# A change to a kernel

A Trainium2 kernel in raw Bass. Each change is traced through the code before it is run; then its result is given, and at the end why.

## The inputs

From the reference program:

~~~python
D_MODEL = 1024
BATCH = 1
SEQ = 512
DEPTH = 2
CHUNK = 64
N_A_LAYERS = DEPTH // 2
N_B_LAYERS = DEPTH - N_A_LAYERS
SSM_EXPAND = 2
D_INNER = SSM_EXPAND * D_MODEL
SSM_HEAD_DIM = 64
SSM_HEADS = D_INNER // SSM_HEAD_DIM
SSM_GROUPS = 8
SSM_HEADS_PER_GROUP = SSM_HEADS // SSM_GROUPS
D_STATE = 128
D_CONV = 4
CONV_DIM = D_INNER + 2 * SSM_GROUPS * D_STATE
D_IN_PROJ = 2 * D_INNER + 2 * SSM_GROUPS * D_STATE + SSM_HEADS
DT_MIN = 1e-3
DT_MAX = 1e-1
SB_HEADS = 16
SB_HEAD_DIM = D_MODEL // SB_HEADS
SB_WIDTH = SB_HEADS * SB_HEAD_DIM
Q_BLOCK = 128
D_FF = 4 * D_MODEL
DEEPNORM_ALPHA = (2 * DEPTH) ** 0.25
DEEPNORM_BETA = (8 * DEPTH) ** -0.25
LN_EPS = 1e-5
RMS_EPS = 1e-5
DEPTH_2 = 1
HEAD_DIM = 64
RWKV_HEADS = 8
RWKV_WIDTH = RWKV_HEADS * HEAD_DIM
ATT_HEADS = 8
ATT_WIDTH = ATT_HEADS * HEAD_DIM
IDX_HEADS = 8
IDX_DIM = 64
DECAY_RANK = 64
AAA_RANK = 64
GATE_RANK = 128
MAX_TOPK = 256
ROPE_THETA = 10000.0
D_FF_2 = ((8 * D_MODEL // 3 + 255) // 256) * 256
def setup_inputs(seed=0):
    out = dict(first_inputs(seed))
    for name, value in second_inputs(seed + 1).items():
        if name != "x":
            out[name + "_2"] = value
    return out
def setup_inputs(seed=0):
    import zlib
    import numpy as np
    out = dict(_drawn_inputs(seed))
    spreads = {}
    factors = {'ssm_conv_b': 2.854, 'k_k_2': 46.237, 'k_a_2': 2.833, 'lnx_g_2': 3.516, 'lnx_b_2': 24.234}
    for name, (base, spread) in spreads.items():
        noise = np.random.default_rng([zlib.crc32(name.encode()), seed]).standard_normal(out[name].shape)
        drawn = base * np.exp(spread * noise) if base else spread * noise
        out[name] = __import__('jax').numpy.asarray(drawn.astype(out[name].dtype))
    for name, factor in factors.items():
        out[name] = (out[name] * factor).astype(out[name].dtype)
    return out
~~~

## The kernel

This version passes the check below. Parts that the changes do not touch are left out, as marked.

~~~python
import itertools
import math
from contextlib import ExitStack
import numpy as np
import concourse.bass as bass
from concourse import mybir
F32 = mybir.dt.float32
F32R = mybir.dt.float32r
ALU = mybir.AluOpType
ACT = mybir.ActivationFunctionType
AX_X = mybir.AxisListType.X
P = 128
SEQ = 512
# ... lines 14 to 30 left out
SSM_GROUPS = 8
# ... lines 32 to 45 left out
NHEAD = 8
# ... lines 47 to 61 left out
class Gemm:
    def __init__(self, kit, w, k_tiles, c0, cols, feature, k_from=0, banks=BANKS):
        self.kit, self.feature, self.banks = kit, feature, banks
        self.chunk0, self.tile0, self.phase0 = len(kit.chunks), kit.tiles, kit.phase_tile0
        self.parts = []
# ... lines 67 to 82 left out
    def tensor(self, pe, x, after=None, norm=None):
        kit = self.kit
# ... lines 85 to 100 left out
    def part(self, pe, x, i, tile, n, blocks):
        kit = self.kit
        tiles = n // P if self.feature else NT
        for b, (k0, nk) in enumerate(blocks):
            pe.wait_ge(kit.chunk_split, i + b + 1)
            w = kit.split_ring[(i + b) % SPLIT]
            for m in range(tiles):
                t = tile + m
                if b == 0 and t - self.phase0 >= self.banks:
                    pe.wait_ge(kit.tile_free, t - self.banks + 1)
                out = kit.psum[:, (t - self.phase0) % self.banks, 0:WIDE if self.feature else n]
                for k in range(nk):
                    xk = x(k0 + k)
                    pairs = ((w.high, xk.high), (w.low, xk.high), (w.high, xk.low))
                    for q, (wp, xp) in enumerate(pairs):
                        first = b == 0 and k == 0 and q == 0
                        last = b == len(blocks) - 1 and k == nk - 1 and q == 2
                        if self.feature:
                            mm = pe.matmul(out, wp[:, k, m * P:(m + 1) * P], xp, start=first, stop=last)
                        else:
                            mm = pe.matmul(out, xp[:, m * P:(m + 1) * P], wp[:, k, 0:n], start=first, stop=last)
                if b == len(blocks) - 1:
                    mm.then_inc(kit.tile_ready, 1)
                elif m == tiles - 1:
                    mm.then_inc(kit.part_used, 1)
                yield
# ... lines 127 to 133 left out
        kit = self.kit
# ... lines 135 to 161 left out
    def halves(self, pe, x, n, blocks, norm):
        kit = self.kit
        half = SEQ // 2
        for s in range(2):
            norm.wait_read(pe, 2 * s + 1)
            cols = slice(s * half, (s + 1) * half)
            for b, (k0, nk) in enumerate(blocks):
# ... lines 169 to 172 left out
                for m in range(n // P):
# ... lines 174 to 177 left out
                    for k in range(nk):
                        xk = x(k0 + k)
                        for q, (wp, xp) in enumerate(((w.high, xk.high), (w.low, xk.high), (w.high, xk.low))):
                            first = b == 0 and k == 0 and q == 0
                            last = b == len(blocks) - 1 and k == nk - 1 and q == 2
# ... lines 183 to 198 left out
class Project:
    def __init__(self, kit, w, k_tiles, k_from=0):
        self.kit = kit
# ... lines 202 to 224 left out
        kit = self.kit
# ... lines 226 to 237 left out
    def tensor(self, pe, x, before=None, norm=None):
        kit = self.kit
# ... lines 240 to 251 left out
        for t in range(NT):
            for n in range(2):
                for b, (k0, nk) in enumerate(self.tail):
# ... lines 255 to 261 left out
                    last = b == len(self.tail) - 1
# ... lines 263 to 276 left out
        self.eng, self.sem, self.n = eng, sem, 0
# ... lines 278 to 287 left out
class Kit:
# ... lines 289 to 291 left out
        self.psum = self.tensor_psum("psum", [P, BANKS, WIDE])
# ... lines 293 to 310 left out
    def tensor_sb(self, name, shape, dtype=F32):
        return self.ctx.enter_context(self.nc.sbuf_tensor(name, shape, dtype))
    def split_chunks(self, pool, upto):
        for i in range(self.split_done, min(upto, len(self.chunks))):
            _, _, nk, _, n = self.chunks[i]
# ... lines 316 to 325 left out
    def tensor_psum(self, name, shape):
        return self.ctx.enter_context(self.nc.psum_tensor(name, shape, F32))
# ... lines 328 to 331 left out
    def sem(self, name):
        return self.ctx.enter_context(self.nc.semaphore(name))
# ... lines 334 to 345 left out
class Norm:
    def __init__(self, kit, m, gemm, alpha, mode, eps, gain=None, final=None):
        self.kit, self.m, self.gemm, self.alpha, self.mode, self.gain = kit, m, gemm, alpha, mode, gain
# ... lines 349 to 404 left out
    def inverse(self, dve, step, t, root):
        m = self.m
        dve.wait_ge(self.s_std, self.root0 + self.roots * t + root + 1)
        r, w, ms = m.rstd[:, t:t + 1], m.std[:, t:t + 1], m.ms[:, t:t + 1]
        step(dve.reciprocal(r, w))
        step(dve.tensor_scalar(w, r, r, ms, ALU.mult, ALU.mult))
        step(dve.tensor_scalar(w, w, -0.5, 1.5, ALU.mult, ALU.add))
        step(dve.tensor_scalar(r, r, w, None, ALU.mult))
        return r
    def vector(self, dve):
        m = self.m
        step = self.kit.vector_chain(dve)
# ... lines 417 to 478 left out
    def rows(self, act, gain, bias=None):
        act.dma_start(self.m.rows[:, 0, :], gain.partition_broadcast(P)).then_inc(self.s_rows, 16)
        if bias is not None:
            act.dma_start(self.m.rows[:, 1, :], bias.partition_broadcast(P)).then_inc(self.s_rows, 16)
def project_norm(nc, kit, m, w, k_tiles, x, alpha, tag, gain=None, mode="ln", eps="ln", late=False):
# ... lines 484 to 497 left out
    kit.norm = norm
    return tensor, vector, scalar, gpsimd
def cut_pair_masks(kit, m, pool):
    cut = Chain(pool, m.pair_masks_cut)
# ... lines 502 to 505 left out
        part = m.pair_mask[:, n, :].rearrange("p (q h r) -> p q h r", h=2, r=b)[:, :, half, :]
        lo = 0 if n == 0 else b
        cut(pool.memset(part, 1.0))
        cut(pool.affine_select(out=part, in_=part, compare_op=ALU.is_ge, fill=0.0, base=-lo,
                               pattern=[[-2 * b, P // (2 * b)], [0, b]], channel_multiplier=1))
        cut(pool.affine_select(out=part, in_=part, compare_op=ALU.is_ge, fill=0.0, base=lo + b - 1,
                               pattern=[[2 * b, P // (2 * b)], [0, b]], channel_multiplier=-1))
def mlp(nc, kit, m, w1, w2, tag, mode="ln", eps="ln", gain=None):
# ... lines 514 to 516 left out
    before = kit.norm
# ... lines 518 to 529 left out
    def scalar(act):
        norm.rows(act, *m.ln_rows[tag])
# ... lines 532 to 544 left out
        step = kit.vector_chain(dve)
# ... lines 546 to 559 left out
    kit.norm = norm
# ... lines 561 to 569 left out
def setup(nc, kit, m, a):
# ... lines 571 to 576 left out
    def gpsimd(pool):
        base = Chain(pool, s_base)
        fills = [(m.ident, 0.0), (m.ones, 1.0), (m.upper, 1.0), (m.upper_strict, 1.0),
# ... lines 580 to 585 left out
        cut = Chain(pool, s_sel)
        cut.mark(pool.affine_select(out=m.ident[:, :], in_=m.ident[:, :], compare_op=ALU.not_equal, fill=1.0, base=0,
# ... lines 588 to 590 left out
    def scalar(act):
        for n in range(2 * NT):
            act.wait_ge(s_tr, n + 1)
            t, j = n // 2, n % 2
            act.activation(m.xin.high[:, 4 * j:4 * j + 4, t * P:(t + 1) * P],
                           kit.psum[:, n % 4, :].rearrange("p (q c) -> p q c", q=4), ACT.Copy).then_inc(s_high, 1)
        act.wait_ge(s_tr, 2 * NT + 1)
        nrow = sum(n for _, n in ROWS)
        act.activation(m.par_cols[:, 0, 0:nrow], kit.psum[:, 4, 0:nrow], ACT.Copy)
        act.activation(m.par_cols[:, 1, :], kit.psum[:, 4, P:2 * P], ACT.Copy)
    def tensor(pe):
        pe.wait_ge(s_sel, 1)
        for n in range(2 * NT):
# ... lines 604 to 608 left out
            for q in range(4):
                mm = pe.transpose(kit.psum[:, n % 4, q * P:(q + 1) * P], m.h[:, t, (4 * j + q) * P:(4 * j + q + 1) * P],
                                  m.ident[:, :])
            mm.then_inc(s_tr, 1)
        pe.wait_ge(s_par, 16 * (len(ROWS) + 4))
        nrow = sum(n for _, n in ROWS)
        pe.transpose(kit.psum[:, 4, 0:nrow], m.par_rows[0:nrow, 0, :], m.ident[0:nrow, 0:nrow])
        pe.transpose(kit.psum[:, 4, P:2 * P], m.par_rows[:, 1, :], m.ident[:, :]).then_inc(s_tr, 1)
# ... lines 617 to 625 left out
def more_constants(kit, m, pool):
    cut = Chain(pool, m.constants_cut)
    for t, sign, b in ((m.upper, 1, 0), (m.upper_strict, 1, -1), (m.neg_lower, -1, 0)):
        cut.mark(pool.affine_select(out=t[:, :], in_=t[:, :], compare_op=ALU.is_ge, fill=0.0, base=b,
                                    pattern=[[sign, P]], channel_multiplier=-sign))
    cut(pool.tensor_scalar(m.ident_r, m.ident, 1.0, 0.0, ALU.mult, ALU.add))
# ... lines 632 to 635 left out
def mamba_in(nc, kit, m, a):
# ... lines 637 to 652 left out
    def tensor(pe):
        def turn(j):
            for n in range(4 * j, 4 * j + 4):
# ... lines 656 to 660 left out
                for c in range(NT):
                    mm = pe.transpose(kit.psum[:, BK + n % 2, c * P:(c + 1) * P], tile(n)[:, c * P:(c + 1) * P],
                                      m.ident[:, :])
                mm.then_inc(s_tr, 1)
        g.tensor(pe, m.x_tile, after=lambda j: turn(j - 1) if j >= 1 else None)
# ... lines 666 to 673 left out
    def vector(dve):
        step = kit.vector_chain(dve)
        for n in range(XBC_TILES):
# ... lines 677 to 682 left out
            for d in (1, 2):
                step(dve.scalar_tensor_tensor(out=acc[:, d:], in0=ps[:, :SEQ - d], scalar=w[3 - d], in1=acc[:, d:],
                                              op0=ALU.mult, op1=ALU.add))
            dve.scalar_tensor_tensor(out=acc[:, 3:], in0=ps[:, :SEQ - 3], scalar=w[0], in1=acc[:, 3:],
# ... lines 687 to 695 left out
        step(dve.scalar_tensor_tensor(out=m.dt[:, :, :], in0=m.dt_raw[:, :, :], scalar=0.0, in1=m.dt_abs[:, :, :],
                                      op0=ALU.max, op1=ALU.add))
# ... lines 698 to 705 left out
    def scalar(act):
        def turned(n):
# ... lines 708 to 710 left out
            act.activation(dst, kit.psum[:, BK + n % 2, :].rearrange("p (c d) -> p c d", c=NT), ACT.Copy).then_inc(s_tf, 1)
# ... lines 712 to 716 left out
        act.activation(m.head_rows[:, 1, :], m.head_rows[:, 1, :], ACT.Exp).then_inc(s_exp, 1)
        act.wait_ge(s_abs, 1)
        act.activation(m.dt_abs[:, :, :], m.dt_abs[:, :, :], ACT.Exp, scale=-1.0).then_inc(s_exp, 1)
        act.wait_ge(s_exp, 2)
        act.activation(m.dt_abs[:, :, :], m.dt_abs[:, :, :], ACT.Ln, bias=m.one).then_inc(s_exp, 1)
        act.wait_ge(s_cs, 1)
        cs, end = kit.psum[:, 6, 0:P], kit.psum[:, 7, 0:P]
        act.activation(m.ncs[:, :, :].rearrange("p a b -> p (a b)"), cs, ACT.Copy, scale=-1.0)
        act.activation(m.ecs[:, :, :].rearrange("p a b -> p (a b)"), cs, ACT.Exp)
        act.activation(m.eend[:, :, :].rearrange("p a b -> p (a b)"), end, ACT.Exp).then_inc(s_cr, 1)
        act.wait_ge(s_sum, 1)
        act.activation(m.wend[:, :, :], m.wend[:, :, :], ACT.Exp).then_inc(s_we, 1)
# ... lines 729 to 733 left out
def mamba_scan(nc, kit, m, a):
# ... lines 735 to 741 left out
    STEPS = NT * SSM_GROUPS
    GW = HPG * 64
# ... lines 744 to 747 left out
    def tensor(pe):
        def first(i):
# ... lines 750 to 782 left out
        for i in range(STEPS + 2):
            if i < STEPS:
                first(i)
            if i >= 2:
                second(i - 2)
    def scalar(act):
        for i in range(STEPS):
# ... lines 790 to 793 left out
            for r in range(HPG):
                h = g * HPG + r
                ins = act.activation(m.decay[:, i % 3, r, :], kit.psum[:, 2 + i % 2, r * P:(r + 1) * P], ACT.Exp,
                                     bias=m.ncs[:, c, h:h + 1])
            ins.then_inc(s_e, 1)
    def gpsimd(pool):
# ... lines 800 to 814 left out
        for i in range(STEPS):
            weigh(i)
            skip(i)
    def vector(dve):
# ... lines 819 to 845 left out
        for i in range(STEPS + 1):
            if i < STEPS:
# ... lines 848 to 851 left out
def mamba_gate(nc, kit, m, a):
# ... lines 853 to 860 left out
    GW = D_INNER // SSM_GROUPS
    def tensor(pe):
        g.tensor(pe, m.x_tile)
        for n in range(X_TILES):
# ... lines 865 to 870 left out
            for c in range(NT):
                mm = pe.transpose(kit.psum[:, n % 4, c * P:(c + 1) * P], m.y[:, c, n * P:(n + 1) * P], m.ident[:, :])
            mm.then_inc(s_tr, 1)
    def scalar(act):
        act.dma_start(m.h, a["x"].rearrange("b (t p) d -> (b p) t d", p=P)).then_inc(m.h_landed, 16)
        for n in range(g.count):
# ... lines 877 to 880 left out
            if n % NT == NT - 1:
                j = n // NT
                act.wait_ge(s_ss, j + 1)
                act.activation(m.gstd[:, :, 2 * j:2 * j + 2], m.gss[:, :, 2 * j:2 * j + 2], ACT.Sqrt, bias=m.eps["rms"],
                               scale=1.0 / GW).then_inc(s_std, 1)
        for n in range(X_TILES):
            act.wait_ge(s_tr, n + 1)
            act.activation(m.y_tile(n).high, kit.psum[:, n % 4, :], ACT.Copy, scale=m.col("norm_w", n))\
               .then_inc(s_yhigh, 1)
    def vector(dve):
        step = kit.vector_chain(dve)
        def norm(j):
            dve.wait_ge(s_std, j + 1)
            r = m.gstd[:, :, 2 * j:2 * j + 2]
            step(dve.reciprocal(r, r))
# ... lines 896 to 898 left out
        for n in range(g.count):
# ... lines 900 to 906 left out
            for q in range(2):
                yq = y[:, q * GW:(q + 1) * GW]
                step(dve.tensor_tensor_reduce(out=m.sq_tmp[:, 0:GW], in0=yq, in1=yq, scale=1.0, scalar=0.0,
# ... lines 910 to 921 left out
def sb_project(nc, kit, m, a):
# ... lines 923 to 925 left out
    before = kit.norm
# ... lines 927 to 930 left out
    def scalar(act):
        for g, dst in ((gq, m.qF), (gk, m.kF)):
            for n in range(g.count):
                ps = g.wait_tile(act, n)
                act.activation(dst[:, n, :], ps, ACT.Copy, scale=HD ** -0.5 if g is gq else 1.0)\
                   .then_inc(kit.tile_free, 1)
        for n in range(gv.count):
            ps = gv.wait_tile(act, n)
            act.activation(m.vTok[:, n % NT, (n // NT) * WIDE:(n // NT + 1) * WIDE], ps, ACT.Copy)\
# ... lines 940 to 943 left out
def sb_attend(nc, kit, m, a):
# ... lines 945 to 958 left out
    SPANS = [(2, 896, 384, (2, 3)), (1, 512, 384, (1,)), (0, 0, 512, (0,))]
    NS = len(SPANS)
    def bank(h, b, q=None):
        n, c = BANK[b]
        c += (0 if q is None else q - b * P)
        return kit.psum[:, 3 * (h % 2) + n, c:BANK[b][1] + SEQ - b * P]
    def packed(buf, h, b, q=None):
        c = START[b] + (0 if q is None else q - b * P)
        return buf[:, h % 2, c:START[b] + SEQ - b * P]
    def own_queries(buf, h, n):
        _, c, w, blocks = SPANS[n]
# ... lines 970 to 972 left out
    def later(h, b, q=None):
        c = {1: 0, 0: 2 * P}[b]
        return m.later[:, h % 2, c + (0 if q is None else q - (b + 1) * P):c + SEQ - (b + 1) * P]
    def rows(h):
        return slice((h % 2) * 64, (h % 2) * 64 + 64)
    def tensor(pe):
        def logits(h):
            for n, (_, _, _, blocks) in enumerate(SPANS):
                if h >= 2:
                    pe.wait_ge(s_w, NS * (h - 2) + n + 1)
                for b in blocks:
                    mm = pe.matmul(bank(h, b), m.kF[rows(h), h // 2, b * P:(b + 1) * P], m.qF[rows(h), h // 2, b * P:],
                                   start=(b != 3), stop=True, skip_group_check=True)
                mm.then_inc(s_z, 1)
        def exponents(h):
            for n, (_, _, _, blocks) in enumerate(SPANS):
                pe.wait_ge(s_lo, NS * h + n + 1)
                for b in blocks:
# ... lines 991 to 995 left out
                    elif b < 2:
# ... lines 997 to 1000 left out
        def out(h):
            if h >= 2:
                pe.wait_ge(s_of, h - 1)
            o = kit.psum[rows(h), 6 + h % 2, :]
# ... lines 1005 to 1017 left out
    def scalar(act):
        act.preload_act_table_set("natural_log_exp_and_others")
        def ln(h):
            for n, (bk, c, w, _) in enumerate(SPANS):
# ... lines 1022 to 1028 left out
            act.activation(t, t, ACT.Exp, scale=-1.0).then_inc(s_exp, 1)
            act.wait_ge(s_exp, h + 1)
            act.activation(t, t, ACT.Ln, bias=m.one).then_inc(s_ln, 1)
        ln(0)
        for h in range(SB_HEADS + 1):
            if h + 1 < SB_HEADS:
                ln(h + 1)
            if h < SB_HEADS:
                if h >= 2:
                    act.wait_ge(s_o, h - 1)
                for n, (bk, c, w, _) in enumerate(SPANS):
                    act.wait_ge(s_x, NS * h + n + 1)
                    act.activation(m.wt[:, h % 2, c:c + w], kit.psum[:, 3 * (h % 2) + bk, 0:w], ACT.Exp)\
                       .then_inc(s_w, 1)
            if h >= 1:
                act.wait_ge(s_o, h)
                act.activation(m.xin.high[rows(h - 1), (h - 1) // 2, :], kit.psum[rows(h - 1), 6 + (h - 1) % 2, :], ACT.Copy)\
                   .then_inc(s_oh, 1)
    def vector(dve):
        step = kit.vector_chain(dve)
        def softplus(h):
            dve.wait_ge(s_ln, h + 1)
            for n, (bk, c, w, _) in enumerate(SPANS):
# ... lines 1052 to 1061 left out
        def low(h):
            dve.wait_ge(s_oh, h + 1)
            dve.tensor_tensor(m.xin.low[rows(h), h // 2, :], kit.psum[rows(h), 6 + h % 2, :],
                              m.xin.high[rows(h), h // 2, :].bitcast(F32), ALU.subtract).then_inc(s_of, 1)
# ... lines 1066 to 1098 left out
        mm = pe.matmul(kit.psum[:, bank, n:n + 2], m.sqF[:, t, c * P:(c + 1) * P],
                       m.halves.rearrange("p (g d) -> p g d", g=2)[:, :, 0], start=True, stop=True)
    return mm
def spread_heads(kit, m, pe, bank, t):
    for c in range(NT):
        n = 2 * (NT * t + c)
        for g in range(2):
            mm = pe.matmul(kit.psum[g * 64:g * 64 + 64, bank, c * P:(c + 1) * P],
                           m.by_head[:, n + g:n + g + 1].broadcast_to([P, 64]), m.ident[:, :], start=True, stop=True)
    return mm
def second_front(nc, kit, m, a):
# ... lines 1110 to 1112 left out
    gl = Gemm(kit, w_in, KD, 12 * P, 2 * P, True, banks=NT)
    gk = Gemm(kit, w_in, KD, 4 * P, RW, True, banks=NT)
    gr = Gemm(kit, w_in, KD, 0, RW, True, banks=NT)
    gv = Gemm(kit, w_in, KD, 8 * P, RW, True, banks=NT)
    before = kit.norm
    WIDE_ROWS = [12, 13, 4, 5, 6, 7, 0, 1, 2, 3, 8, 9, 10, 11]
# ... lines 1119 to 1124 stand in the diff
    s_rot = kit.sem("index_rotated")
    s_tr = kit.sem("index_transposed")
    s_tf = kit.sem("index_transpose_read")
    s_ix = kit.sem("index_products_ready")
    s_relu = kit.sem("index_relu_ready")
    s_acc = kit.sem("index_terms_added")
    s_fut = kit.sem("future_filled")
    s_rq = kit.sem("queries_keys_rotated")
    s_qt = kit.sem("queries_keys_transposed")
    s_qf = kit.sem("queries_keys_read")
    s_sh = kit.sem("shift_own_part_ready")
    s_lg = kit.sem("logits_ready")
# ... lines 1137 to 1142 stand in the diff
    s_o = kit.sem("sparse_out_ready")
    s_yc = kit.sem("sparse_out_copied")
    s_up = kit.sem("lora_weights_landed")
    s_lin = kit.sem("lora_inputs_ready")
    s_lo = kit.sem("lora_products_ready")
# ... lines 1148 to 1157 left out
    def block(t):
        return slice(t * P, (t + 1) * P)
# ... lines 1160 to 1164 left out
    def bias(t):
        at = t * (t + 1) // 2 * P
        return m.bias_r[:, at:at + (t + 1) * P]
    def pair(p):
        t, hp = p // NHP, p % NHP
        return t, hp, (t + 1) * P
    def landed(p):
        if p < 0 or p >= PAIRS or p % 8 < 6:
            return []
        n = 2 + 4 * (p // 8) + 2 * (p % 8 - 6)
        return [n, n + 1]
    def tensor(pe):
        qkv = ga.stream(pe, m.x_tile)
        wide = itertools.chain(*(g.stream(pe, m.x_tile) for g in (gl, gk, gr, gv)))
        def go_on(stream, n):
            for _ in range(n):
                next(stream)
        def turn_index(t):
            pe.wait_ge(s_rot, t + 1)
            for j in range(2):
# ... lines 1185 to 1188 left out
                if j == 0:
                    for q in range(4):
                        mm = pe.transpose(kit.psum[:, bank, q * P:(q + 1) * P], m.idxTok[:, t, q * P:(q + 1) * P],
                                          m.ident[:, :])
                else:
                    for s in range(2):
                        mm = pe.matmul(kit.psum[half(s), bank, s * P:(s + 1) * P], m.idxTok[:, t, ATT:ATT + HD],
                                       m.ident[:, :], start=True, stop=True)
                mm.then_inc(s_tr, 1)
        def index_pair(p):
            t, hp, n = pair(p)
# ... lines 1200 to 1203 left out
            for s in range(2):
                pe.matmul(kit.psum[:, 4 + (2 * p + s) % 4, 0:n], m.idxF[half(s), hp, block(t)], m.kidx[half(s), 0:n],
                          start=True, stop=True).then_inc(s_ix, 1)
        def turn_qk(t):
            if t == 0:
                pe.wait_ge(s_relu, STEPS)
            pe.wait_ge(s_rq, t + 1)
            for j in range(2):
# ... lines 1212 to 1214 left out
                for q in range(4):
                    k = 4 * j + q
                    mm = pe.transpose(kit.psum[:, 4 + n % 4, q * P:(q + 1) * P], m.qkTok[:, t, k * P:(k + 1) * P],
                                      m.ident[:, :])
                mm.then_inc(s_qt, 1)
        def logits(p):
            t, hp, n = pair(p)
# ... lines 1222 to 1225 left out
            for s in range(2):
                pe.matmul(kit.psum[:, 4 + s, 0:n], m.attq[half(s), hp, block(t)], m.attk[half(s), hp, 0:n],
# ... lines 1228 to 1230 left out
            for s in range(2):
                pe.matmul(kit.psum[:, 4 + s, 0:n], m.ident_r[:, :], bias(t), start=False, stop=True).then_inc(s_lg, 1)
        def turn(i):
            t = pair(i // 2)[0]
            pe.wait_ge(s_sc, i + 1)
# ... lines 1236 to 1242 stand in the diff
            pe.wait_ge(s_tc, 2 * p + 2)
            if p >= 1:
                pe.wait_ge(s_yc, p)
            for b in range(t + 1):
                for s in range(2):
                    mm = pe.matmul(kit.psum[half(s), 7, 0:P], m.vT[:, b, (2 * hp + s) * 64:(2 * hp + s + 1) * 64],
                                   m.probT[:, s, block(b)], start=(b == 0), stop=(b == t), skip_group_check=True)
# ... lines 1250 to 1256 left out
        for p in range(PAIRS):
# ... lines 1258 to 1263 left out
        for p in range(PAIRS + 2):
            if p < PAIRS:
# ... lines 1266 to 1269 left out
            if 1 <= p <= PAIRS:
                turn(2 * p - 2)
            go_on(wide, 1)
            if 1 <= p <= PAIRS:
# ... lines 1274 to 1276 left out
        pe.wait_ge(s_yc, PAIRS)
        for t in range(NHP):
            if t >= 2:
                pe.wait_ge(s_act, 2 * t - 2)
            for s in range(2):
                pe.matmul(kit.psum[:, 4 + (2 * t + s) % 4, :], m.up_w[half(s), block(t)], m.rwF[half(s), 12, :],
# ... lines 1283 to 1293 left out
    def scalar(act):
        act.dma_start(m.rope[:, :, :], a["rope"].rearrange("(t p) c -> p t c", p=P)).then_inc(s_cs, 16)
        def take(g, n):
            j, t, w = n // NT, n % NT, g.parts[n // NT][0]
# ... lines 1298 to 1300 left out
            act.activation(dst, ps[:, 0:w], ACT.Copy).then_inc(kit.tile_free, 1)
        def copy_index(t):
            act.wait_ge(s_tr, 2 * t + 1)
            ps = kit.psum[:, 4 + (2 * t) % 4, :]
            act.activation(m.idxF[:, :, block(t)], ps.rearrange("p (q c) -> p q c", q=4), ACT.Copy).then_inc(s_tf, 1)
            act.wait_ge(s_tr, 2 * t + 2)
            ps = kit.psum[:, 4 + (2 * t + 1) % 4, :]
            act.activation(m.kidx[0:64, block(t)], ps[0:64, 0:P], ACT.Copy)
            act.activation(m.kidx[64:P, block(t)], ps[64:P, P:2 * P], ACT.Copy).then_inc(s_tf, 1)
        def relu(i):
            n = pair(i // 2)[2]
# ... lines 1312 to 1315 left out
        def copy_qk(t):
            for j in range(2):
# ... lines 1318 to 1320 left out
                if j == 0:
                    act.activation(m.attq[:, :, block(t)], ps, ACT.Copy, scale=HD ** -0.5).then_inc(s_qf, 1)
                else:
                    act.activation(m.attk[:, :, block(t)], ps, ACT.Copy).then_inc(s_qf, 1)
        def own_part(n):
            f = WIDE_ROWS[n]
            act.wait_ge(kit.tile_ready, gl.tile0 + n + 1)
            ps = kit.psum[:, (gl.tile0 - gl.phase0 + n) % NT, :]
            act.activation(m.rwF[:, f, :], ps, ACT.Copy, scale=m.rest_mu[:, f:f + 1]).then_inc(s_sh, 1)
# ... lines 1330 to 1338 stand in the diff
            act.wait_ge(s_pt, i + 1)
            if i >= 2:
                act.wait_ge(s_o, i // 2)
# ... lines 1342 to 1347 stand in the diff
            act.activation(m.ybF[:, hp, block(t)], kit.psum[:, 7, 0:P], ACT.Copy).then_inc(s_yc, 1)
        for n in range(gi.count):
            take(gi, n)
        copy_index(0)
        copy_index(1)
        for t in range(2, NT):
# ... lines 1354 to 1356 left out
        for p in range(PAIRS):
# ... lines 1358 to 1364 left out
            take(ga, n)
        act.wait_ge(s_mu, 1)
        for t in range(NT):
            copy_qk(t)
        own_part(0)
        own_part(1)
# ... lines 1371 to 1380 stand in the diff
                sparse_out(p - 2)
            for n in landed(p):
                own_part(n)
        act.wait_ge(kit.tile_free, gl.tile0 + 2)
        act.activation(m.rwF[0:64, 12, :], m.rwF[0:64, 12, :], ACT.Tanh).then_inc(s_lin, 1)
        act.activation(m.rwF[:, 13, :], m.rwF[:, 13, :], ACT.Sigmoid).then_inc(s_lin, 1)
        for t in range(NHP):
            act.wait_ge(s_lo, 2 * t + 1)
            act.activation(m.sg[:, t, :], kit.psum[:, 4 + (2 * t) % 4, :], ACT.Sigmoid, bias=m.col("w0", t)).then_inc(s_act, 1)
            act.wait_ge(s_lo, 2 * t + 2)
            act.activation(m.aF[:, t, :], kit.psum[:, 4 + (2 * t + 1) % 4, :], ACT.Sigmoid, bias=m.col("a0", t))\
# ... lines 1392 to 1396 left out
        for t in range(NHP):
# ... lines 1398 to 1402 left out
            for c in range(NT):
                mid, nmid = m.mid[:, 0, t, c:c + 1], m.mid[:, 1, t, c:c + 1]
                act.activation(e[:, 0, block(c)], m.prev_cs[:, t % 2, block(c)], ACT.Exp, bias=mid, scale=-DECAY_UNIT)
                act.activation(e[:, 1, block(c)], m.cs[:, t % 2, block(c)], ACT.Exp, bias=mid, scale=-DECAY_UNIT)
                act.activation(e[:, 2, block(c)], m.cs[:, t % 2, block(c)], ACT.Exp, bias=nmid, scale=DECAY_UNIT)
            act.activation(m.emid[:, :, t], m.mid[:, 1, t, :], ACT.Exp).then_inc(s_ex, 1)
    def gpsimd(pool):
        for t in range(NT):
            kit.split_chunks(pool, ga.chunk0 + 10 + t)
            pool.wait_ge(s_acc, (t + 1) * NHEAD)
            last = score(t)[:, t * P:]
            pool.affine_select(out=last, in_=last, compare_op=ALU.is_ge, fill=FUTURE,
# ... lines 1415 to 1421 left out
    def vector(dve):
        step = kit.vector_chain(dve)
# ... lines 1424 to 1434 left out
        def add_term(i):
            t, hp, n = pair(i // 2)
            h = i % NHEAD
            dve.wait_ge(s_relu, i + 1)
            r, w, sc = m.relu[:, i % 2, 0:n], m.widx[:, t, h:h + 1], score(t)
            if h == 0:
                dve.tensor_scalar(sc, r, w, 0.0, ALU.mult, ALU.add).then_inc(s_acc, 1)
# ... lines 1442 to 1460 stand in the diff
            dve.tensor_scalar(bias(t), sc, -FAR, FAR, ALU.mult, ALU.add).then_inc(s_bias, 1)
        def shift(n):
            f = WIDE_ROWS[n]
            dve.wait_ge(s_sh, n + 1)
            p, ps = m.rwF[:, f, :], kit.psum[:, (gl.tile0 - gl.phase0 + n) % NT, :]
            dve.scalar_tensor_tensor(out=p[:, 1:], in0=ps[:, :SEQ - 1], scalar=m.col("mu", f), in1=p[:, 1:],
                                     op0=ALU.mult, op1=ALU.add).then_inc(kit.tile_free, 1)
        def peak(i):
            n = pair(i // 2)[2]
# ... lines 1470 to 1483 stand in the diff
        for t in range(NT):
            gi.wait_free(dve, NT + t)
            step(rotate(t, m.idxTok[:, t, 0:ATT + HD], NHEAD + 1))
            dve.tensor_copy(m.widx[:, t, :], m.idxTok[:, t, ATT + HD:IDXW]).then_inc(s_rot, 1)
        for i in range(STEPS):
            add_term(i)
# ... lines 1490 to 1514 stand in the diff
            step(dve.tensor_scalar(kk, k, m.col("k_k", t), None, ALU.mult))
            dve.tensor_tensor(m.sqF[:, t, :], kk, kk, ALU.mult).then_inc(s_kk, 1)
        for t in range(NHP):
            k, ae = m.rwF[:, 4 + t, :], m.tmpF[:, 0, :]
            dve.wait_ge(s_act, 2 * t + 2)
            step(dve.tensor_scalar(ae, m.aF[:, t, :], -1.0, m.col("k_a", t), ALU.add, ALU.mult))
            step(dve.scalar_tensor_tensor(out=k, in0=ae, scalar=1.0, in1=k, op0=ALU.add, op1=ALU.mult))
            if t == 0:
                dve.wait_ge(s_kr, 1)
                step(dve.tensor_scalar(m.by_head[:, :], m.by_head[:, :], 1e-12, None, ALU.max))
                dve.reciprocal(m.by_head[:, :], m.by_head[:, :]).then_inc(s_ki, 1)
# ... lines 1526 to 1528 left out
        def scan(t):
# ... lines 1530 to 1532 left out
            for c in range(NT):
                step.mark(dve.tensor_tensor_scan(cs[:, block(c)], m.ones[:, :], sg[:, block(c)], 0.0, ALU.mult, ALU.add))
# ... lines 1535 to 1539 left out
        def scale(t):
# ... lines 1541 to 1544 left out
        for t in range(NHP + 1):
            if t < NHP:
                scan(t)
            if t == 0:
                for n in range(10, 14):
                    shift(n)
            if t >= 1:
                scale(t - 1)
    return tensor, vector, scalar, gpsimd
def rwkv_scan(nc, kit, m, a):
# ... lines 1555 to 1578 left out
    def rows(g):
# ... lines 1580 to 1588 left out
    def block(c):
        return slice(c * P, (c + 1) * P)
    def head(h):
        return slice(h * 64, (h + 1) * 64)
    kap = lambda g, q, blk: m.kkF[rows(g), q, blk]
    rho = lambda g, q, blk: m.rwF[rows(g), q, blk]
    bet = lambda g, q, blk: m.aF[rows(g), q, blk]
    gam = lambda g, q, blk: m.rwF[rows(g), 4 + q, blk]
    PAIRS = [(kap, bet), (bet, kap), (gam, kap), (bet, rho), (gam, rho)]
    GQ = [(g, q) for g in range(2) for q in range(NHP)]
    def tensor(pe):
        def turn(c):
# ... lines 1601 to 1603 left out
            for n, src in enumerate((m.kkF, m.aF, m.rwF, m.rwF)):
                off = (0, 0, 4, 8)[n]
                for q in range(NHP):
                    mm = pe.transpose(kit.psum[:, n, q * P:(q + 1) * P], src[:, off + q, block(c)], m.ident[:, :])
                mm.then_inc(s_tt, 1)
        def pairs(c, k0, k1):
            for k in range(k0, k1):
                (left, right), g = PAIRS[k // 2], k % 2
# ... lines 1612 to 1614 left out
                elif k < RINGP:
# ... lines 1616 to 1618 left out
                for q in range(NHP):
                    mm = pe.matmul(kit.psum[:, pair_bank(k), q * P:(q + 1) * P], left(g, q, block(c)),
                                   right(g, q, block(c)), start=True, stop=True)
                mm.then_inc(s_pr, 1)
        def level(c, lv):
# ... lines 1624 to 1626 left out
            def turn_x(lv, g):
                pe.wait_ge(s_xu, level_step(c, lv, g) + 1)
                for q in range(NHP):
                    mm = pe.transpose(quad(4 + g)[:, q], m.X[d][:, g, q, :], m.ident[:, :])
# ... lines 1631 to 1650 left out
        def mixes(c):
# ... lines 1652 to 1659 left out
            for g, q in GQ:
                mm = pe.matmul(quad(7)[rows(g), q], m.kapC[d][:, head(2 * q + g)], m.X[d][:, g, q, :],
                               start=True, stop=True)
            mm.then_inc(s_w, 1)
        def state_reads(c):
# ... lines 1665 to 1668 left out
            for g, q in GQ:
                z = kit.psum[:, 6 + g, q * 64:(q + 1) * 64]
                mm = pe.matmul(z, m.X[d][:, g, q, :], m.D[:, head(2 * q + g)], start=True, stop=(c == 0))
                if c > 0:
                    mm = pe.matmul(z, m.WT[rows(g), q, :], m.S[d][rows(g), q, :], start=False, stop=True)
            mm.then_inc(s_z, 1)
        def new_state(c):
# ... lines 1676 to 1679 left out
            for g, q in GQ:
                n, hd = kit.psum[rows(g), 6, q * 64:(q + 1) * 64], head(2 * q + g)
# ... lines 1682 to 1684 left out
        def outputs(c):
            d = c % 2
            for g, q in GQ:
                if g == 1 and q == 0 and c < NT - 1:
                    pe.wait_ge(s_nr, c + 1)
                y, hd = quad(7 - g)[rows(g), q], head(2 * q + g)
                pe.matmul(y, m.SA[:, hd], m.br[d][:, g, q, :], start=True, stop=False)
                mm = pe.matmul(y, m.vC[d][:, hd], m.gr[d][:, g, q, :], start=False, stop=(c == 0))
                if c > 0:
                    mm = pe.matmul(y, m.S[d][rows(g), q, :], rho(g, q, block(c)), start=False, stop=True)
# ... lines 1695 to 1709 left out
        for part in (mixes, state_reads, new_state, outputs):
            part(NT - 1)
    def scalar(act):
        def copies(c):
# ... lines 1714 to 1716 left out
            for n, dst in enumerate((m.kapC, m.betC, m.gamC, m.vC)):
                act.wait_ge(s_tt, 4 * c + n + 1)
                act.activation(dst[d][:, :], kit.psum[:, n, :], ACT.Copy).then_inc(s_tr, 1)
        def mixes(c):
            act.wait_ge(s_d, c + 1)
            act.activation(m.D[:, :], kit.psum[:, 6, :], ACT.Copy).then_inc(s_dc, 1)
            act.wait_ge(s_w, c + 1)
            act.activation(m.WT, quad(7), ACT.Copy).then_inc(s_dc, 1)
        def corrections(c):
            act.wait_ge(s_z, c + 1)
            sa = m.SA[:, :].rearrange("p (q g d) -> p q g d", g=2, d=64)
            for g in range(2):
                ins = act.activation(sa[:, :, g, :], kit.psum[:, 6 + g, 0:NHP * 64].rearrange("p (q d) -> p q d", d=64),
                                     ACT.Copy, scale=-1.0)
            ins.then_inc(s_sa, 1)
        def outputs(c):
            act.wait_ge(s_y, c + 1)
            for g in range(2):
                act.activation(m.yaF[rows(g), :, block(c)], quad(7 - g)[rows(g)], ACT.Copy).then_inc(s_yc, 1)
        for c in range(NT):
# ... lines 1737 to 1740 left out
            for lv in range(1, LEVELS):
                for g in range(2):
                    act.wait_ge(s_u, level_step(c, lv, g) + 1)
                    act.activation(m.U[:, g], quad(g), ACT.Copy).then_inc(s_uc, 1)
                if lv == 2 and c >= 1:
                    outputs(c - 1)
        for part in (mixes, corrections, outputs):
# ... lines 1748 to 1758 left out
    def vector(dve):
        step = kit.vector_chain(dve)
        def masks(c):
# ... lines 1762 to 1766 left out
            for k in range(PAIR_STEPS):
# ... lines 1768 to 1770 left out
                if n == 0:
                    step(dve.tensor_copy(m.kb[:, g], ps))
                    step(dve.tensor_tensor(m.Y[:, g], m.kb[:, g], across(m.pair_mask[:, 1, :], NHP), ALU.mult))
                    dve.tensor_tensor(m.Y[:, g], across(m.ident[:, :], NHP), m.Y[:, g], ALU.subtract).then_inc(s_pm, 1)
                elif n == 1:
                    x = m.X[d][:, g]
                    step(dve.tensor_tensor(x, ps, across(m.pair_mask[:, 0, :], NHP), ALU.mult))
                    dve.tensor_tensor(x, across(m.ident[:, :], NHP), x, ALU.subtract).then_inc(s_pm, 1)
# ... lines 1779 to 1808 left out
def rwkv_finish(nc, kit, m, a):
# ... lines 1810 to 1817 left out
    s_inv = kit.sem("head_inverse_ready")
# ... lines 1819 to 1826 left out
    def tensor(pe):
# ... lines 1828 to 1840 left out
        pe.wait_ge(s_inv, 1)
        for t in range(NHP):
            spread_heads(kit, m, pe, t, t).then_inc(s_spread, 1)
    def scalar(act):
# ... lines 1845 to 1849 left out
        act.activation(m.by_head[:, :], kit.psum[:, 0, 0:m.by_head.shape[1]], ACT.Sqrt, bias=m.eps["lnx"], scale=1.0 / HD)\
           .then_inc(s_rt, 1)
        for t in range(NHP):
# ... lines 1853 to 1855 left out
            act.activation(m.yaR.high[:, t, :], m.yaF[:, t, :], ACT.Copy).then_inc(s_high, 1)
        for t in range(NHP):
            act.activation(m.ybR.high[:, t, :], m.ybF[:, t, :], ACT.Copy).then_inc(s_yb, 1)
    def vector(dve):
        step = kit.vector_chain(dve)
# ... lines 1861 to 1872 left out
        dve.reciprocal(m.by_head[:, :], m.by_head[:, :]).then_inc(s_inv, 1)
# ... lines 1874 to 1889 left out
def merge(nc, kit, m, a):
# ... lines 1891 to 1907 left out
    def scalar(act):
        for j, (ga, gb, ya, yb) in enumerate(plan):
# ... lines 1910 to 1916 left out
            for n in range(4):
                act.wait_ge(s_sum, 4 * j + n + 1)
                act.activation(m.mergedR.high[:, 4 * j + n, :], m.gate_a[:, n, :], ACT.Copy).then_inc(s_high, 1)
# ... lines 1920 to 1936 left out
def ffn(nc, kit, m, a, final):
# ... lines 1938 to 1947 left out
    before = kit.norm
    norm = Norm(kit, m, down[1], 1.0, "last", "norm", final=final)
# ... lines 1950 to 1960 left out
    def scalar(act):
        norm.rows(act, m.normf)
        n = 0
        for q, sub in enumerate(plan):
            for gg, gu in sub:
# ... lines 1966 to 1971 left out
                for i in range(gu.count):
# ... lines 1973 to 1975 left out
                    act.activation(m.hid.high[:, n + i - HALF[q], :], m.gate_a[:, (n + i) % 4, :], ACT.Copy)\
# ... lines 1977 to 2004 left out
class Memory:
    def __init__(self, kit):
        self.h = self.own(kit, "residual", NT, D)
        xin = kit.tensor_sb("x_split", [P, 2, KD, SEQ], F32R)
        self.xin = Split(xin[:, 0], xin[:, 1])
        consts = kit.tensor_sb("constants", [P, 7, P])
        self.ident, self.ones, self.upper, self.upper_strict, self.halves, self.neg_ones, self.neg_lower = \
# ... lines 2012 to 2026 left out
        self.nmax, self.psum_row = (kit.tensor_sb(n, [P, 4, 1]) for n in ("neg_max", "prob_sum"))
        self.prec = kit.tensor_sb("prob_inverse", [P, 2, 1])
# ... lines 2029 to 2031 left out
        self.rows = self.part(self.rows_mem, 0, 2, D)
# ... lines 2033 to 2035 left out
        hid = kit.nc.alloc_sbuf_tensor_at("hidden_split", [P, 2, HID, SEQ], F32R, offset=big_at)
# ... lines 2037 to 2049 left out
        self.bcF = self.part(b, 0, 2 * SSM_GROUPS, SEQ)
        self.past_r = self.hid.low[:, 8, 0:P]
        self.xring = self.part(b, 8192, 8, SEQ)
# ... lines 2053 to 2061 left out
        self.relu_tmp, self.sq_tmp2 = self.part(b, 16384, 2, SEQ), self.part(b, 17408, 2, SEQ)
        self.unit = self.part(b, 16384, NT, D)
        self.qF, self.kF = self.part(b, 0, KD, SEQ), self.part(b, 4096, KD, SEQ)
# ... lines 2065 to 2067 left out
        self.rwF = self.part(b, 0, RW_COLS // P, SEQ)
        self.qkTok = self.part(b, 3072, NT, 2 * ATT)
        self.vT = self.part(b, 11264, NT, ATT)
        self.idxTok = self.part(b, 13312, NT, IDXW)
        self.attq = self.part(b, 15648, NHP, SEQ)
        self.attk = self.part(b, 17696, NHP, SEQ)
        self.rope_tmp = self.part(b, 2048, 2, SEQ)
        self.kidx = self.part(s, 0, SEQ)
        self.idxF = self.part(r, 0, 4, SEQ)
# ... lines 2077 to 2083 stand in the diff
        self.sqF = self.part(b, 15360, NHP, SEQ)
        self.tmpF = self.part(b, 17408, 1, SEQ)
        self.eF = [self.part(b, 17920, 3, SEQ), self.part(r, 512, 3, SEQ)]
        self.cs, self.prev_cs = self.part(s, 0, 2, SEQ), self.part(b, 19456, 2, SEQ)
        self.up_w = self.part(r, 0, RW)
        places = [self.part(b, 11264, 2, NHP, P), self.part(b, 12288, 2, NHP, P)] + \
# ... lines 2090 to 2092 left out
        self.X, self.gk, self.br, self.gr = (
            [first, self.part(w, 1024 * n, 2, NHP, P)]
            for n, first in enumerate((X0, gk0, br0, self.part(s, 0, 2, NHP, P))))
# ... lines 2096 to 2099 left out
        self.bonus = self.part(b, 17408, NHP, SEQ)
# ... lines 2101 to 2104 left out
        self.gate_a, self.gate_b = self.part(b, 16384, 4, SEQ), self.part(b, 18432, 4, SEQ)
# ... lines 2106 to 2117 left out
    def part(self, mem, at, *dims):
        ap = mem[:, at:at + int(np.prod(dims))]
        names = "abcd"[:len(dims)]
        if len(dims) == 1:
            return ap
        return ap.rearrange(f"p ({' '.join(names)}) -> p {' '.join(names)}", **dict(zip(names, dims)))
    def col(self, name, k):
        return self.par_cols[:, 0, self.col0[name] + k:self.col0[name] + k + 1]
def build(nc, a, out):
    with ExitStack() as ctx:
        kit = Kit(nc, ctx)
# ... lines 2129 to 2137 left out
        plan = [
# ... lines 2139 to 2155 left out
            ("last", lambda: ffn(nc, kit, m, a, out)),
# ... lines 2157 to 2166 left out
        block = ctx.enter_context(nc.Block())
# ... lines 2168 to 2176 left out
        @block.sync
        def _(sp):
# ... lines 2179 to 2188 left out
            rows = out.rearrange("(t p) d -> p t d", p=P)
            for t in range(NT):
                sp.wait_ge(m.last_norm.s_norm, m.last_norm.tok0 + t + 1)
                sp.dma_start(rows[:, t, :], m.h[:, t, :]).then_inc(out_written, 16)
            sp.wait_ge(out_written, 16 * NT)
        @block.tensor
        def _(pe):
            run(pe, 0)
        @block.vector
        def _(dve):
            run(dve, 1)
        @block.scalar
        def _(act):
            run(act, 2)
        @block.gpsimd
        def _(pool):
# ... lines 2205 to 2215 left out
def kernel(**inputs):
# ... lines 2217 to 2233 left out
    out = nc.dram_tensor("out_dram", (1, SEQ, D), F32, kind="ExternalOutput").ap()
# ... lines 2235 to 2237 left out
~~~

## The check

Each version is built for the chip and then run in the instruction-level simulator with its race detector on. The run must end, and the outputs must be finite and agree with the reference within bounds. A version can fail by a data race, a semaphore race, a deadlock, NaN or inf, wrong values, a read of memory that it has not written, or a refusal by the build. The simulator fills memory that was never written with NaN and refuses most reads of bytes that still belong to an earlier tile.

## Change 1, to the kernel above

~~~diff
--- before.py
+++ after.py
@@ -1119,6 +1119,7 @@
     STEPS = NT * NHEAD
     PAIRS = STEPS // 2
     ROUNDS = TOPK // 8
+    CHOICE = [2, 2, 2, 2, 3, 3, 2, 3, 3, 3, 3, 4]
     IDX_SCALE = HD ** -0.5 * NHEAD ** -0.5
     s_mu = kit.sem("shift_weights_ready")
     s_cs = kit.sem("rope_table_landed")
@@ -1137,6 +1138,7 @@
     s_bias = kit.sem("key_bias_ready")
     s_max = kit.sem("logit_max_ready")
     s_p = kit.sem("exponentials_ready")
+    s_inv = kit.sem("row_inverse_ready")
     s_sc = kit.sem("probabilities_ready")
     s_pt = kit.sem("probabilities_transposed")
     s_tc = kit.sem("probabilities_copied")
@@ -1236,7 +1238,7 @@
             if i >= 1:
                 pe.wait_ge(s_tc, i)
             for b in range(t + 1):
-                mm = pe.transpose(kit.psum[:, 6, block(b)], m.prob[:, i % 2, block(b)], m.ident[:, :])
+                mm = pe.transpose(kit.psum[:, 6, block(b)], m.prob[:, i % 4, block(b)], m.ident[:, :])
             mm.then_inc(s_pt, 1)
         def out(p):
             t, hp, n = pair(p)
@@ -1330,9 +1332,9 @@
         def exp(i):
             n = pair(i // 2)[2]
             act.wait_ge(s_max, i + 1)
-            if i >= 2:
-                act.wait_ge(s_pt, i - 1)
-            act.activation(m.prob[:, i % 2, 0:n], kit.psum[:, 4 + i % 2, 0:n], ACT.Exp, bias=m.nmax[:, i % 4, :],
+            if i >= 4:
+                act.wait_ge(s_pt, i - 3)
+            act.activation(m.prob[:, i % 4, 0:n], kit.psum[:, 4 + i % 2, 0:n], ACT.Exp, bias=m.nmax[:, i % 4, :],
                            accum_out=m.psum_row[:, i % 4, :]).then_inc(s_p, 1)
         def copy(i):
             n = pair(i // 2)[2]
@@ -1342,6 +1344,12 @@
             else:
                 act.wait_ge(s_acc, STEPS)
             act.activation(m.probT[:, i % 2, 0:n], kit.psum[:, 6, 0:n], ACT.Copy).then_inc(s_tc, 1)
+        def normalise(p):
+            n = pair(p)[2]
+            act.wait_ge(s_inv, p + 1)
+            for s in range(2):
+                x = m.prob[:, (2 * p + s) % 4, 0:n]
+                act.activation(x, x, ACT.Copy, scale=m.prec[:, s, :]).then_inc(s_sc, 1)
         def sparse_out(p):
             t, hp, n = pair(p)
             act.wait_ge(s_o, p + 1)
@@ -1371,10 +1379,11 @@
         for p in range(PAIRS + 2):
             if p < PAIRS:
                 exp(2 * p)
+                exp(2 * p + 1)
             if 1 <= p <= PAIRS:
                 copy(2 * p - 2)
             if p < PAIRS:
-                exp(2 * p + 1)
+                normalise(p)
             if 1 <= p <= PAIRS:
                 copy(2 * p - 1)
             if p >= 2:
@@ -1442,19 +1451,19 @@
             else:
                 dve.wait_ge(s_acc, i)
                 dve.scalar_tensor_tensor(out=sc, in0=r, scalar=w, in1=sc, op0=ALU.mult, op1=ALU.add).then_inc(s_acc, 1)
-        def choose(t, part=0, parts=1):
+        def choose(t, rounds=ROUNDS, first=True, last=True):
             sc, wk = score(t), m.work[:, 0:(t + 1) * P]
-            if part == 0:
+            if first:
                 dve.wait_ge(s_fut, t + 1)
             if t == 0:
                 step(dve.tensor_scalar(sc, sc, FUTURE / 2, None, ALU.is_ge))
             else:
-                if part == 0:
+                if first:
                     step(dve.tensor_scalar(wk, sc, IDX_SCALE, None, ALU.mult))
-                for _ in range(ROUNDS // parts):
+                for _ in range(rounds):
                     step(dve.max(m.best[:, :], wk))
                     step(dve.match_replace(wk, m.best[:, :], wk, REMOVED))
-                if part < parts - 1:
+                if not last:
                     return
                 step(dve.tensor_scalar(wk, wk, REMOVED, None, ALU.is_equal))
                 step(dve.scalar_tensor_tensor(out=sc, in0=sc, scalar=FUTURE / 2, in1=wk, op0=ALU.is_ge, op1=ALU.mult))
@@ -1470,14 +1479,10 @@
             dve.wait_ge(s_lg, i + 1)
             dve.tensor_reduce(m.nmax[:, i % 4, :], kit.psum[:, 4 + i % 2, 0:n], AX_X, ALU.max, negate=True)\
                .then_inc(s_max, 1)
-        def normalise(p):
-            n = pair(p)[2]
+        def inverse(p):
             dve.wait_ge(s_p, 2 * p + 2)
             rows = slice((2 * p) % 4, (2 * p) % 4 + 2)
-            step(dve.reciprocal(m.prec[:, :, 0], m.psum_row[:, rows, 0]))
-            for s in range(2):
-                x = m.prob[:, s, 0:n]
-                dve.tensor_scalar(x, x, m.prec[:, s, :], None, ALU.mult).then_inc(s_sc, 1)
+            dve.reciprocal(m.prec[:, :, 0], m.psum_row[:, rows, 0]).then_inc(s_inv, 1)
         mu0 = m.col0["mu"]
         dve.tensor_scalar(m.rest_mu, m.par_cols[:, 0, mu0:mu0 + RW_COLS // P], -1.0, 1.0, ALU.mult, ALU.add).then_inc(s_mu, 1)
         dve.wait_ge(s_cs, 16)
@@ -1490,25 +1495,26 @@
             if i == NHEAD:
                 choose(0)
             elif i >= 2 * NHEAD:
-                choose(1, i - 2 * NHEAD, 2 * NHEAD)
+                choose(1, 1, i == 2 * NHEAD, i == STEPS - 1)
         for t in range(NT):
             ga.wait_free(dve, NT + t)
             if t >= 1:
                 dve.wait_ge(s_rq, t)
             rotate(t, m.qkTok[:, t, :], 2 * NHEAD).then_inc(s_rq, 1)
-        choose(2)
         shift(0)
         shift(1)
         for p in range(PAIRS + 2):
-            if 1 <= p <= PAIRS:
-                normalise(p - 1)
-            for n in landed(p - 1):
-                shift(n)
-            if p < NHEAD:
-                choose(3, p, NHEAD)
             if p < PAIRS:
                 peak(2 * p)
                 peak(2 * p + 1)
+            if p < 7:
+                choose(2, CHOICE[p], p == 0, p == 6)
+            elif p < 12:
+                choose(3, CHOICE[p], p == 7, p == 11)
+            for n in landed(p):
+                shift(n)
+            if p < PAIRS:
+                inverse(p)
         dve.wait_ge(s_o, PAIRS)
         for t in range(NHP):
             k, kk = m.rwF[:, 4 + t, :], m.kkF[:, t, :]
@@ -2077,7 +2083,7 @@
         self.rope = self.part(s, 512, NT, HD)
         self.relu, self.score, self.work = self.part(b, 7168, 2, SEQ), self.part(b, 8192, 1280), self.part(b, 9472, SEQ)
         self.bias_r = self.hid.low[:, 0:3, :].rearrange("p a b -> p (a b)")
-        self.prob, self.probT = self.part(b, 9984, 2, SEQ), self.part(b, 7168, 2, SEQ)
+        self.prob, self.probT = self.part(b, 4096, 4, SEQ), self.part(b, 7168, 2, SEQ)
         self.ybF = self.part(b, 13312, NHP, SEQ)
         self.kkF, self.aF, self.sg = (self.part(b, 7168 + 2048 * n, NHP, SEQ) for n in range(3))
         self.yaF = self.kkF
~~~

### Trace

1. Hunks in order.
   - `CHOICE` list: new, with twelve round counts.
   - `s_inv`: a new semaphore in `second_front`.
   - PE `turn`: reads `m.prob[:, i % 4]` instead of `i % 2`; bank 6 is unchanged.
   - ACT `exp`: four prob slots, waits `s_pt` at i - 3 from i = 4; reads banks 4 and 5.
   - ACT `normalise(p)`: new; waits `s_inv`, scales prob by `m.prec`, increments `s_sc`.
   - ACT loop: both `exp` calls first, `normalise(p)` between the two copies.
   - DVE `choose`: takes rounds/first/last instead of part/parts.
   - DVE `normalise` becomes `inverse`: a reciprocal into `m.prec`, then `s_inv`.
   - DVE loops: `choose(1, 1, ...)`; `choose(2)` moves into the pair loop; the order becomes peak, choose, `landed(p)` shifts, `inverse(p)`.
   - `Memory`: `prob` moves from b 9984 (2 slots) to b 4096 (4 slots).

2. `CHOICE`. Entries 0..6 sum to 2+2+2+2+3+3+2 = 16, and entries 7..11 to 3+3+3+3+4 = 16. `choose(1, 1, ...)` runs for i = 16..31, 16 trips of one round. The old form ran `ROUNDS // 16` rounds per trip over the same 16 trips. The line of `TOPK` is left out, but all three tiles now get 16 rounds, which suits ROUNDS = 16.

3. `choose` flags. For t = 2, first is p == 0 and last is p == 6. For t = 3, first is p == 7 and last is p == 11. `m.work` and `m.best` are never used by two tiles at once, because tile 2 ends at p = 6 and tile 3 starts at p = 7. `choose(0)` uses the defaults and takes the t == 0 branch. Bias for t = 2 is needed by pairs 8..11 and written at p = 6; bias for t = 3 is needed by pairs 12..15 and written at p = 11. The order on DVE is early enough.

4. New place of `prob`. It covers floats 4096..6143 of b. `qkTok` starts at 3072 with 4 x 1024 floats, so the new slots lie on its token tiles 1 and 2. Can `exp(0)` overwrite them before PE transposes them? `exp(0)` waits `s_max` 1; `peak(0)` waits `s_lg` 1; that comes from a bias matmul of `logits(0)`. The Trainium skill states that matmuls start and complete in program order. ACT itself calls `copy_qk(t)` for all four tiles before the loop, so every transposed tile has already been read. This overlap is ordered.

5. `rwF` is 14 x 512 floats from 0, so prob also lies on rows 8..11. `WIDE_ROWS` gives those rows to n = 10..13. `landed` returns for p = 6: n = 2 + 0 + 0, so [2, 3]; p = 7: [4, 5]; p = 14: [6, 7]; p = 15: [8, 9]. Tiles 10..13 are shifted by `for n in range(10, 14)` after the pair loop. Their `own_part` lines are left out, but none comes from `landed`; after the loop ACT has passed `copy(31)`, whose `s_pt` 32 follows the last read of prob. `own_part(0)` and `(1)` write rows 12 and 13, floats 6144..7167, above prob.

6. Slot reuse. `exp(4)` writes slot 0 after `act.wait_ge(s_pt, i - 3)`, i.e. 1, raised after `turn(0)`. `exp(31)` waits 28, raised by `turn(27)`, the previous reader of slot 3. In-place `normalise(p)` follows `s_inv` p + 1, which follows `s_p` 2p + 2, so both exponentials have landed. ScalarE may scale by a [P, 1] pointer operand in SBUF.

7. `m.prec` has one pair of columns. `inverse(p + 1)` waits `s_p` 2p + 4, from `exp(2p + 3)`, which ACT issues after `normalise(p)`. The Trainium skill describes ScalarE's queue as strict FIFO, so the earlier reads are behind that increment. `psum_row` slots come back at `exp(2p + 4)`, after ACT has passed `s_inv` p + 1. Both orders stand.

8. First trips, p = 0. DVE: `peak(0)`, `peak(1)`, two rounds of `choose(2)`, `landed(0)` = [], `inverse(0)` gives `s_inv` 1. ACT: `exp(0)`, `exp(1)`, then `normalise(0)` waits `s_inv` 1 and gives `s_sc` 2. At p = 1 ACT does `exp(2)`, `exp(3)`, `copy(0)` (needs `turn(0)`, needs `s_sc` 1), then `normalise(1)`. These trips advance.

9. Trips p = 1..5 have the same form, since `p % 8 < 6` gives an empty list. Does the order still work where `landed` is not empty? Trip p = 6 on DVE: `peak(12)`, `peak(13)`, last part of `choose(2)`, then
   `for n in landed(p): shift(n)` with n = 2, 3, and only after it `inverse(6)`.
   `shift(2)` begins with `dve.wait_ge(s_sh, n + 1)`, i.e. `s_sh` >= 3.

10. Who raises `s_sh` to 3? Among the printed lines it is incremented only in `own_part`. `own_part(0)` and `own_part(1)` run before ACT's loop and give 2. `own_part(2)` comes from `for n in landed(p): own_part(n)` at the end of an ACT trip; with p = 6 being the first non-empty one, it stands at the end of ACT's trip 6.

11. Before that point ACT's trip 6 runs `exp(12)`, `exp(13)`, `copy(10)`, `normalise(6)`. `normalise(6)` holds `act.wait_ge(s_inv, p + 1)`, i.e. 7. `s_inv` rises by one per `inverse`; trips 0..5 gave 6. The seventh is `inverse(6)`, which DVE issues after `shift(2)` and `shift(3)`.

12. The circle is thus: DVE at `shift(2)` waits for ACT's `own_part(2)`; ACT at `normalise(6)` waits for DVE's `inverse(6)`; each lies behind the other on an in-order queue. Could an earlier increment open it? `s_inv` is new and has only `inverse`; `s_sh` could reach 3 only through `own_part(2)`. The removed code used `landed(p - 1)` on DVE, so DVE's `shift(2)` stood in trip 7 after `normalise(6)`, and ACT did not wait on DVE's shift before `own_part(2)`. The one-trip lag that kept these apart is gone, and ACT's new wait closes the loop.

13. Remaining places. `inverse` drops the `step` around the reciprocal, but its only reader is on ACT behind `s_inv`. `peak` moves ahead of the inverse; its nmax slot is reused two pairs later, behind new logits, whose own waits are left out. No earlier certain fault shows in trips 0..5.

14. Weighing: the new prob region, its slots, `prec` and the round counts all hold on the printed lines. The wait circle at p = 6 depends on no timing, since both sides are fixed program order on DVE and ACT. The forecast is that the kernel stops there, with `s_sh` at 2 and `s_inv` at 6.

Verdict before the run: it deadlocks (chance of passing: 3 in 100).

### Result

The version deadlocked.

~~~text
DeadlockException: Deadlock detected!
simulate(): machine quiescent with 22 timeline(s) still parked — deadlock:
  core 0 I-16061: parked on SemWait { wait: SyncWait { sync_type: semaphore, id: 182, ant_name: Some("shift_own_part_ready"), wait_mode: sem_ge_imm, wait_value: Some(3), wait_reg: None }, receive_overhead_ns: 7 }
  core 0 I-18718: parked on SemWait { wait: SyncWait { sync_type: semaphore, id: 187, ant_name: Some("row_inverse_ready"), wait_mode: sem_ge_imm, wait_value: Some(7), wait_reg: None }, receive_overhead_ns: 8 }
[cut]
~~~

## Trying a fix

Steps 9 to 12 found it: `shift_own_part_ready` parked at 3 is `shift(2)`, and `row_inverse_ready` parked at 7 is `normalise(6)`; the rest is cut. The repair tried here issues `inverse(p)` before the shifts of `landed(p)`, which keeps ScalarE's scaling and clears every non-empty trip.

~~~diff
--- before.py
+++ after.py
@@ -1512,8 +1512,8 @@
             elif p < 12:
                 choose(3, CHOICE[p], p == 7, p == 11)
+            if p < PAIRS:
+                inverse(p)
             for n in landed(p):
                 shift(n)
-            if p < PAIRS:
-                inverse(p)
         dve.wait_ge(s_o, PAIRS)
         for t in range(NHP):
~~~

`inverse(6)` now needs only `s_p` 14, which `exp(13)` raises before `normalise(6)`, so ACT can reach `own_part(2)` and release `shift(2)`. Trips 7, 14 and 15 open likewise. Counts and memory do not change. The remaining risk is a fault that the stop hid, such as a left-out wait of `logits` or the later writes over `prob` on rows 8 to 11; the printed orders make that unlikely. Chance of passing: 90 in 100.

The patched version passed the check.

The run confirms that the circle is gone and that no fault it hid shows in the simulator; the patched version was not run on a chip. The patch cures the fault: it only reorders two DVE calls, adds no wait and keeps every part of the change, with the shifts still in their own trip. The forecast's doubt about the waits of `logits` concerned left-out lines. No other printed place needs the same mending.

## Why change 1 failed

The rule comes from the code: a wait cannot be met by an increment that its own blocked queue must first allow. Before the change the one-trip lag on DVE protected these lines. The Trainium skill gives ScalarE and VectorE strict FIFO queues, and its hang page names unsatisfiable semaphore waits as a cause, so a chip would hang too (not run).

The trace in hindsight. Steps 9 to 12 decided it, and they hold. Recounted: `landed` gives [2, 3], [4, 5], [6, 7] and [8, 9] at p = 6, 7, 14 and 15; both halves of `CHOICE` sum to 16; `prob` covers floats 4096 to 6143. The patched version keeps the new `prob` region, the `prec` handover and the round counts, which settles those doubts for the simulator only. Step 2 inferred ROUNDS = 16 with `TOPK` left out, and step 5 leaned on unprinted `own_part` calls for tiles 10 to 13.

To carry over. When work such as the scaling in `normalise` moves to another engine with a new semaphore, follow the queues through each kind of trip, those where a conditional list is non-empty included, and check that their waits close no circle in which each wait can be met only by an increment that stands behind another of these waits. The order of two calls in one trip, such as `inverse(p)` and the shifts of `landed(p)`, may be what keeps the queues apart.
